# Transformer block: pooling and gated-recurrence mixer, then MLP, seven-product matmuls

A Trainium2 kernel in Tile, and a series of changes to it. Each change is traced through the code, then its result is given.

The kernel takes 512 tokens of width 2048 through a norm, projections into pooling and recurrence paths, an output mix with residual, a second norm and an MLP of width 8192. TensorE does the main matrix products on fp32 operands split into two F32R parts, hi and lo, and the output mix and the MLP use a seven-product block scheme many of whose operands are sums of blocks. The output mix runs 28 slots, mslots; the lists that mplan has for a slot m mostly prepare the operands of later slots, and evac_half moves the banks oa and og into the row tiles. Most of the prepared operands live in the pool pairs, tag "pp", with six slots, and the mixer's working tiles live in the pool hg, which late_pools closes in step 6 to open yp and tp2. Tile derives the waits between conflicting accesses from the recorded reads and writes of each tile, so the order in which the code issues accesses fixes which value each reader gets.

## The inputs

The reference program's inputs, by name, type and shape:

~~~text
x: float32 [1, 512, 2048]
w_in: float32 [1, 2048, 5120]
pool_w: float32 [1, 4, 256, 256]
pool_b: float32 [1, 4, 256]
pool_scale: float32 [1, 1024]
lb_logits: float32 [2, 1024]
hgrn_norm_w: float32 [1, 1024]
w_out: float32 [1, 2048, 2048]
norm_mix_pre: float32 [1, 2048]
norm_mix_post: float32 [1, 2048]
norm_mlp_pre: float32 [1, 2048]
norm_mlp_post: float32 [1, 2048]
w_mlp_in: float32 [1, 2048, 8192]
w_mlp_out: float32 [1, 8192, 2048]
~~~

## The kernel

This version passes the check below. Parts that the changes do not touch are left out, as marked.

~~~python
from contextlib import ExitStack
import concourse.bass as bass
import concourse.tile as tile
from concourse import mybir
from concourse.masks import make_identity
from concourse._compat import with_exitstack
F32 = mybir.dt.float32
F32R = mybir.dt.float32r
U32 = mybir.dt.uint32
AF = mybir.ActivationFunctionType
ALU = mybir.AluOpType
AX = mybir.AxisListType
PSUM = bass.MemoryType.PSUM
P = 128
T = 512
NT = T // P
D = 2048
DFF = 8192
HW = 1024
EPS = 1e-6
PAD = 16
LEVELS = (1, 2, 4, 8, 16, 32, 64)
# ... lines 23 to 43 left out
):
# ... lines 45 to 48 left out
    const = ctx.enter_context(tc.tile_pool(name="const", bufs=1))
    small = ctx.enter_context(tc.tile_pool(name="small", bufs=2))
    pairs = ctx.enter_context(tc.tile_pool(name="pairs", bufs=6))
    wraw = ctx.enter_context(tc.tile_pool(name="wraw", bufs=2))
    wspl = ctx.enter_context(tc.tile_pool(name="wspl", bufs=2))
    dram = ctx.enter_context(tc.tile_pool(name="dram", bufs=1, space=bass.MemoryType.DRAM))
    psg_pool = tc.tile_pool(name="psg", bufs=4, space=PSUM)
    psg = psg_pool.__enter__()
    pss_pool = tc.tile_pool(name="pss", bufs=4, space=PSUM)
    pss = pss_pool.__enter__()
    hg = tc.tile_pool(name="hg", bufs=1)
    hgp = hg.__enter__()
    late = {}
    def junk_tile(shape, name, kind=F32):
        if "tp2" in late:
            return late["tp2"].tile(shape, kind, tag="junk", bufs=1, name=name)
        return hgp.tile(shape, kind, tag="junk", bufs=2, name=name)
    x2_dram = dram.tile([T, D], F32, name="x2_dram")
    h1_dram = dram.tile([DFF // 512, 2, P, 4, 256], F32, name="h1_dram")
    mix_dram = dram.tile([2, 2, 2, P, 4, 256], F32, name="mix_dram")
    sum_dram = {(n2, i, e): dram.tile([P, 4, 512], F32, name=f"ws{n2}{i}{e}")
                for n2 in range(2) for e in range(2) for i in (5, 6, 4, 7)}
    ident = const.tile([P, P], F32, name="ident")
    make_identity(nc, ident)
    ones = const.tile([P, P], F32, name="ones")
    nc.gpsimd.memset(ones, 1.0)
    ones_r = hgp.tile([P, P], F32R, name="ones_r")
    nc.vector.tensor_copy(ones_r, ones)
    masks = {}
    for m in LEVELS[:-2]:
        nb = 64 // m
        mk = hgp.tile([P, nb, m], F32, tag="mask_all", name=f"mask{m}")
# ... lines 81 to 85 left out
        masks[m] = hgp.tile([P, 16 // m, m], F32, name=f"qmask{m}")
        for r in range(0, P, 32):
            nc.gpsimd.tensor_copy(masks[m][r:r + 32], mk[r:r + 32, r // (2 * m):(r + 32) // (2 * m)])
    near_id = hgp.tile([P, 32], F32, name="near_id")
# ... lines 90 to 92 left out
    for w in (2, 4, 8, 16):
        e = hgp.tile([P, w], F32, name=f"edge{w}")
# ... lines 95 to 98 left out
    vec = const.tile([P, 72], F32, name="vec")
    nc.sync.dma_start(vec, vecs)
    neg_hnw = const.tile([P, 8], F32, name="neg_hnw")
    nc.gpsimd.tensor_scalar(out=neg_hnw, in0=vec[:, 32:40], scalar1=-1.0, scalar2=None, op0=ALU.mult)
    eps_t = const.tile([P, 1], F32, name="eps_t")
    nc.vector.memset(eps_t, 4.0 * EPS)
    warm = const.tile([P, 1], F32, name="warm")
    nc.scalar.activation(out=warm, in_=ones[:, 0:1], func=AF.Sqrt)
    def vcol(nm, i):
        return vec[:, voff[nm] + i:voff[nm] + i + 1]
    def vcols(nm, n):
        return vec[:, voff[nm]:voff[nm] + n]
    def rsqrt_tiny(dst, m_ap, n):
        s = small.tile([P, n], F32, name="rs_s")
        nc.scalar.activation(out=s, in_=m_ap, func=AF.Sqrt)
        nc.vector.reciprocal(out=dst, in_=s)
        t = small.tile([P, n], F32, name="rs_t")
# ... lines 116 to 119 left out
    def mean_eps(dst, ss, n):
        nc.vector.tensor_scalar(out=dst, in0=ss, scalar1=1.0 / n, scalar2=EPS, op0=ALU.mult, op1=ALU.add)
    def row_bcast(dst, col):
# ... lines 123 to 126 left out
        else:
            parts, left = [small.tile([P, NT], F32R, name=f"rb_c{k}") for k in range(2)], ones_r
# ... lines 129 to 135 left out
        ps = pss.tile([P, T], F32, tag="s", name="rb_ps")
# ... lines 137 to 139 left out
    class Clock:
        def __init__(self):
            self.tasks = []
        def add(self, gen, wait=0):
            self.tasks.append([wait, gen])
        def tick(self):
            for tk in list(self.tasks):
# ... lines 147 to 153 left out
        def drain(self):
            while self.tasks:
                self.tick()
# ... lines 157 to 161 left out
    def w_dma(pieces=1):
        g = w_dma_gen(pieces)
        if pieces > 1:
            return g
        next(g, None)
    def w_dma_gen(pieces):
# ... lines 168 to 174 left out
        raw = wraw.tile([P, 4, 512], F32, tag="raw", name=f"wr{i}")
# ... lines 176 to 178 left out
        for k in range(0, 4, n):
            nc.sync.dma_start(raw[:, k:k + n, :], src[:, k:k + n, :])
            yield
    def plain_block(n2, a, b, e):
        return w_out[2 + e if a == 1 else e, 2 * n2 + b - 1]
    def flat_block(t):
        return t.rearrange("p a b -> p (a b)")
    def sum_steps(n2):
        for i, src, plus in ((5, (1, 1), (1, 2)), (6, 5, (2, 2)), (4, 6, (2, 1)), (7, (2, 2), (1, 2))):
            for e in range(2):
# ... lines 189 to 193 left out
    def all_sums():
        for n2 in range(2):
            yield from sum_steps(n2)
    weight_sums = all_sums()
    def w_split_gen(pieces):
# ... lines 199 to 205 left out
        hi = wspl.tile([P, 4, 512], F32R, tag="hi", name=f"wh{i}")
        lo = wspl.tile([P, 4, 512], F32R, tag="lo", name=f"wl{i}")
# ... lines 208 to 216 left out
    def w_split(pieces=2):
        for _ in w_split_gen(pieces):
            pass
    def new_pair(nm):
        t = pairs.tile([P, 2, 4, 512], F32R, tag="pp", name=nm)
        return t[:, 0], t[:, 1]
# ... lines 223 to 230 left out
    def first_block(banks, act, w, kt):
        (ah, al), (wh, wl) = act, w
        for oi, (l, r) in enumerate(((wh, ah), (wh, al), (wl, ah))):
            for j in range(4):
                nc.tensor.matmul(banks[j], l[:, kt, j * P:(j + 1) * P], r[:, kt, :], start=oi == 0, stop=False)
    def block(bank, act, w, j, w_stationary, first, last, kts=range(4)):
        (ah, al), (wh, wl) = act, w
        js = slice(j * P, (j + 1) * P)
# ... lines 239 to 248 left out
    def new_banks(name):
        return [psg.tile([P, 512], F32, tag="g", name=f"{name}_{j}") for j in range(4)]
# ... lines 251 to 339 left out
    NC = DFF // 512
    xT = [new_pair(f"xT{u}") for u in range(4)]
    ss_x = const.tile([P, NT, 2], F32, name="ss_x")
    rstd1 = const.tile([P, NT], F32, name="rstd1")
    rbc = const.tile([P, T], F32, name="rbc")
    xts = []
    for u in range(4):
        xt = hgp.tile([P, NT, 512], F32, tag=("Q", "K", "V", "ST")[u], name=f"xt{u}")
# ... lines 348 to 357 left out
    for k in range(2):
        xr = pairs.tile([P, 2, D], F32, tag="pp", name=f"xrow{k}")
        for t in range(2):
            x_rows.append(xr[:, t])
    def load_rows(*ts):
        for t in ts:
            nc.sync.dma_start(x_rows[t], x2d[t * P:(t + 1) * P, :])
    def keep_warm(n):
        ps = pss.tile([P, P], F32, tag="s", name="warm_ps")
        for _ in range(n):
            nc.tensor.matmul(ps, ident, ones, start=True, stop=True)
# ... lines 369 to 379 left out
    def norm1():
# ... lines 381 to 384 left out
        ssr = small.tile([P, NT], F32, name="ssr")
# ... lines 386 to 389 left out
    lbv = hgp.tile([P, 8], F32, name="lbv")
    nomlb = hgp.tile([P, 8], F32, name="nomlb")
    omlb = hgp.tile([P, 8], F32, name="omlb")
    def lower_bound_task():
        mx = small.tile([P, 8], F32, name="lb_mx")
        e0 = small.tile([P, 8], F32, name="lb_e0")
        e1 = small.tile([P, 8], F32, name="lb_e1")
        nc.vector.tensor_tensor(out=mx, in0=vcols("lb0", 8), in1=vcols("lb1", 8), op=ALU.max)
        nc.vector.tensor_tensor(out=e0, in0=vcols("lb0", 8), in1=mx, op=ALU.subtract)
        nc.vector.tensor_tensor(out=e1, in0=vcols("lb1", 8), in1=mx, op=ALU.subtract)
        nc.scalar.activation(out=e0, in_=e0, func=AF.Exp)
        nc.scalar.activation(out=e1, in_=e1, func=AF.Exp)
        nc.vector.tensor_tensor(out=e1, in0=e0, in1=e1, op=ALU.add)
        nc.vector.reciprocal(out=e1, in_=e1)
        nc.vector.tensor_tensor(out=lbv, in0=e0, in1=e1, op=ALU.mult)
        nc.vector.tensor_scalar(out=omlb, in0=lbv, scalar1=-1.0, scalar2=1.0, op0=ALU.mult, op1=ALU.add)
        nc.vector.tensor_scalar(out=nomlb, in0=omlb, scalar1=-1.0, scalar2=None, op0=ALU.mult)
        yield 1
    MX = {}
    def mixed_room(nm):
        MX[nm] = pairs.tile([P, 2, 8, 256], F32R, tag="pp", name=f"mx{nm}")
    def mixed(i, e):
        nm, h = {(1, 0): ("12a", 0), (2, 0): ("12a", 1), (4, 0): ("4", 0), (4, 1): ("4", 1),
                 (1, 1): ("12b", 0), (2, 1): ("12b", 1)}[i, e]
        return MX[nm][:, :, 4 * h:4 * h + 4]
# ... lines 415 to 420 left out
    def pool_chunk(c, tags):
        st = {}
        UW = PAD + T
        def evac(j, bank):
            if j == 0:
                st["U"] = hgp.tile([P, 4, UW], F32, tag=tags[0], name=f"pu{c}")
                nc.gpsimd.memset(st["U"][:, :, 0:PAD], 0.0)
                st["pw"] = hgp.tile([P, 2, 2, 256], F32, tag="ST", name=f"pw{c}")
# ... lines 429 to 433 left out
        def task():
            U = st["U"]
# ... lines 436 to 439 left out
            A = hgp.tile([P, 4, UW], F32, tag=tags[1], name=f"pa{c}")
            B = hgp.tile([P, 4, UW], F32, tag=tags[2], name=f"pb{c}")
            def add(dst, src, sh, lo, sl):
                nc.vector.tensor_tensor(out=dst[:, sl, lo:], in0=src[:, sl, lo:], in1=src[:, sl, lo - sh:UW - sh],
                                        op=ALU.add)
# ... lines 445 to 451 left out
            pw = hgp.tile([P, 2, 2, 2, 256], F32R, tag="K", name=f"ps{c}")
# ... lines 453 to 457 left out
            def split(g, sl, s):
                nc.scalar.copy(out=dh, in_=s[:, sl, PAD:])
                nc.vector.tensor_tensor(out=dl, in0=s[:, sl, PAD:], in1=dh.bitcast(F32), op=ALU.subtract)
            def maps(g):
                for o in range(2):
                    ps = pss.tile([P, 512], F32, tag="s", name="pps")
# ... lines 464 to 508 left out
    class Hgrn:
        def __init__(self, c):
            self.c = c
        def evac_f(self, j, bank):
            if j == 0:
                self.F = hgp.tile([P, 4, T], F32, tag="F", name=f"F{self.c}")
            nc.vector.tensor_tensor(out=self.F[:, j, :], in0=bank, in1=rbc, op=ALU.mult)
        def gates(self):
            self.K = hgp.tile([P, 4, T], F32, tag="K", name=f"K{self.c}")
# ... lines 518 to 528 left out
        def evac_q(self, j, bank):
            if j == 0:
                self.Q = hgp.tile([P, 4, T], F32, tag="Q", name=f"Q{self.c}")
# ... lines 532 to 534 left out
        def evac_v(self, t, bank):
            if t == 0:
                self.V = hgp.tile([P, NT, 512], F32, tag="V", name=f"V{self.c}")
            nc.scalar.activation(out=self.V[:, t, :], in_=bank, func=AF.Copy, scale=rstd1[:, t:t + 1])
        def evac_g(self, t, bank):
            if t == 0:
                self.G = hgp.tile([P, NT, 512], F32, tag="K", name=f"G{self.c}")
            nc.scalar.activation(out=self.G[:, t, :], in_=bank, func=AF.Sigmoid, scale=rstd1[:, t:t + 1])
        def scores(self):
            F, Q, K = self.F, self.Q, self.K
            self.ST = hgp.tile([P, 4, NT, P], F32, tag="ST", name=f"ST{self.c}")
            self.near = hgp.tile([P, 4, NT, 32], F32, tag="near", name=f"near{self.c}")
            pr = hgp.tile([P, 4, T], F32, tag="V", name=f"pr{self.c}")
            def near_sums(pr, n):
                ps = pss.tile([P, 4, NT, n], F32, tag="s", name="cps")
# ... lines 550 to 576 left out
        def level(self, m):
            Q, K = self.Q, self.K
# ... lines 579 to 582 left out
            for h in range(4):
                if h % nh == 0:
                    tiles.append(pss.tile([P, nh, NT, nb, i], F32, tag="s", name="lps"))
# ... lines 586 to 605 left out
        def merge_near(self, m, src):
            dst = self.near.rearrange("p h w (b two i) -> p (h w) b two i", two=2, i=m)
            nc.vector.copy_predicated(dst[:, :, :, 1, :],
                                      masks[m].bitcast(U32).unsqueeze(1).to_broadcast([P, 16, 16 // m, m]), src)
        def place_near(self):
            for r in range(0, P, 32):
                rs = slice(r, r + 32)
                nc.gpsimd.tensor_copy(self.ST[rs, :, :, rs].rearrange("p h w t -> p (h w) t"),
                                      self.near[rs].rearrange("p h w t -> p (h w) t"))
        def decay(self, m, hs):
            NB = (hs.stop - hs.start) * T // (2 * m)
# ... lines 617 to 624 left out
        def states(self):
            self.S = []
            kts = {}
            for h in range(5):
                if h < 4:
                    tp = pss.tile([P, NT, P], F32, tag="s", name="ktps")
                    for w in range(3):
                        nc.tensor.transpose(out=tp[:, w, :], in_=self.K[:, h, w * P:(w + 1) * P], identity=ident)
                    kts[h] = hgp.tile([P, 3, P], F32, tag="KT", bufs=2, name="kt")
                    nc.scalar.copy(out=kts[h], in_=tp[:, 0:3, :])
                if h:
                    g = h - 1
                    kv = pss.tile([P, NT, P], F32, tag="s", name="kvps")
# ... lines 638 to 640 left out
                    S = hgp.tile([P, 3, P], F32, tag=f"S{g}", name=f"S{self.c}_{g}")
                    nc.vector.tensor_copy(S[:, 0, :], kv[:, 0, :])
                    for w in (1, 2):
                        nc.vector.scalar_tensor_tensor(out=S[:, w, :], in0=S[:, w - 1, :],
                                                       scalar=self.F[:, g, w * P + 127:w * P + 128],
                                                       in1=kv[:, w, :], op0=ALU.mult, op1=ALU.add)
                    self.S.append(S)
                yield 1
        def outputs(self):
            c = self.c
            ssh = small.tile([P, 4, NT], F32, name="ssh")
            for h in range(4):
                hs = slice(h * P, (h + 1) * P)
                po = pss.tile([P, NT, P], F32, tag="s", name="po")
# ... lines 655 to 659 left out
                nc.vector.tensor_tensor(out=self.G[:, :, hs], in0=po, in1=self.G[:, :, hs], op=ALU.mult)
                sq = junk_tile([P, 512], "junk")
                nc.scalar.activation(out=sq.rearrange("p (w e) -> p w e", e=P), in_=self.G[:, :, hs], func=AF.Square)
                nc.vector.tensor_reduce(out=ssh[:, h, :], in_=sq.rearrange("p (w e) -> p w e", e=P),
                                        axis=AX.X, op=ALU.add)
                yield 1
            rh = small.tile([P, 4, NT], F32, name="rh")
# ... lines 667 to 674 left out
            for h in range(4):
                ps = pss.tile([P, 512], F32, tag="s", name="ops")
                for w in range(NT):
                    nc.tensor.transpose(out=ps[:, w * P:(w + 1) * P], in_=self.G[:, w, h * P:(h + 1) * P],
                                        identity=ident)
                g = vcol("hnw", 4 * c + h)
                if c == 0:
                    a = mixed(1, 0)
                    nc.scalar.activation(out=a[:, 0, h], in_=ps[:, 0:256], func=AF.Copy, scale=g)
                    nc.vector.scalar_tensor_tensor(out=a[:, 1, h], in0=ps[:, 0:256], scalar=g,
                                                   in1=a[:, 0, h].bitcast(F32), op0=ALU.mult, op1=ALU.subtract)
                neg_g = neg_hnw[:, 4 * c + h:4 * c + h + 1]
                if c == 0:
                    stash(c, 0, h, ps, (g, neg_g), self.Q[:, h, :])
                else:
                    for i, scale, ts in ((6, neg_g, slice(0, 256)), (7, g, slice(256, 512))):
                        nc.scalar.activation(out=SR[1][:, TERM[i], h], in_=ps[:, ts], func=AF.Copy, scale=scale)
                    SR["early"] = self.Q[:, :, 0:256]
                    nc.vector.scalar_tensor_tensor(out=self.Q[:, h, 0:256], in0=ps[:, 256:512], scalar=g,
                                                   in1=SR[1][:, TERM[5], h], op0=ALU.mult, op1=ALU.add)
                yield 1
    hgr = [Hgrn(0), Hgrn(1)]
    pe0, pt0 = pool_chunk(0, ("F", "Q", "V"))
# ... lines 698 to 704 left out
    def chain(*gens):
        for g in gens:
            yield from g()
    first = {}
    ss_m = const.tile([P, NT, 4], F32, name="ss_m")
    X, YZ, HI, LO, A = {}, {}, {}, {}, {}
    late["Y"], ring = [], []
    def late_pools():
        clock.drain()
        hg.__exit__(None, None, None)
        yp = ctx.enter_context(tc.tile_pool(name="yp", bufs=2))
        tp2 = ctx.enter_context(tc.tile_pool(name="tp2", bufs=3))
        late["tp2"], late["yp"] = tp2, yp
        late["Y"].append(yp.tile([P, NT, 1024], F32, tag="Y", name="YR"))
        ring.append(yp.tile([P, 2, 2, 4, 256], F32R, tag="Y", name="ring1"))
        YZ[0] = tp2.tile([P, 4, 512], F32, tag="big", bufs=1, name="YZ0")
        late["wpost"] = [tp2.tile([P, 1024], F32, tag="tmp", bufs=4, name=f"wpost{h}") for h in range(2)]
    def load_wpost(h):
        nc.sync.dma_start(late["wpost"][h], norm_mix_post[0:1, h * 1024:(h + 1) * 1024].broadcast_to([P, 1024]))
    def yrow(t, c0, c1):
        k = c0 // 1024
        return late["Y"][k][:, t, c0 - 1024 * k:c1 - 1024 * k]
    def half_root(y, m, ss):
        nc.scalar.activation(out=y, in_=ss, func=AF.Sqrt, scale=4.0 / D, bias=eps_t)
        nc.vector.tensor_scalar(out=m, in0=ss, scalar1=-4.0 / D, scalar2=-4.0 * EPS, op0=ALU.mult, op1=ALU.add)
        nc.vector.reciprocal(out=y, in_=y)
    def row_rstd(t):
        ss = small.tile([P, 1], F32, name="sst")
        m = small.tile([P, 1], F32, name="msq")
        y = small.tile([P, 1], F32, name="rt_y")
        r = small.tile([P, 1], F32, name="rt")
        nc.vector.tensor_reduce(out=ss, in_=ss_m[:, t, :], axis=AX.X, op=ALU.add)
        half_root(y, m, ss)
        nc.vector.scalar_tensor_tensor(out=r, in0=y, scalar=m, in1=y, op0=ALU.mult, op1=ALU.mult)
        nc.vector.scalar_tensor_tensor(out=r, in0=r, scalar=3.0, in1=y, op0=ALU.add, op1=ALU.mult)
        return r
    ss2 = const.tile([P, NT, 2], F32, name="ss2")
    rstd2 = const.tile([P, NT], F32, name="rstd2")
    def rows_rstd(t0):
        ss = small.tile([P, 2], F32, name="sst2")
        m = small.tile([P, 2], F32, name="msq2")
        y = small.tile([P, 2], F32, name="rt_y2")
        r = small.tile([P, 2], F32, name="rt2")
        nc.vector.tensor_reduce(out=ss, in_=ss_m[:, t0:t0 + 2, :], axis=AX.X, op=ALU.add)
        half_root(y, m, ss)
        nc.vector.tensor_tensor(out=r, in0=y, in1=y, op=ALU.mult)
# ... lines 751 to 753 left out
    def load_xr(i):
        xr = pairs.tile([P, 2, D], F32, tag="pp", name=f"xr{i}")
        for k in range(2):
            t = 2 * i + k
            nc.sync.dma_start(xr[:, k], x2d[t * P:(t + 1) * P, :])
            late["xr", t] = xr[:, k]
    def residual(t, us=range(4)):
        for u in us:
            cs = slice(u * 512, (u + 1) * 512)
            yv = yrow(t, cs.start, cs.stop)
            nc.vector.scalar_tensor_tensor(out=yv, in0=yv, scalar=late["rt", t // 2 * 2][t % 2],
                                           in1=late["xr", t][:, cs], op0=ALU.mult, op1=ALU.add)
    def keep_x2(t, hs=(0, 1)):
        n_out = (2, 2, 1, 0)[t]
        for h in hs:
            dst = out2d if h >= 2 - n_out else x2_dram
            nc.sync.dma_start(dst[t * P:(t + 1) * P, h * 1024:(h + 1) * 1024], late["Y"][h][:, t])
    def norm2_task():
        for group in (((0, 1), (0, 0)), ((1, 1), (1, 0)), ((2, 1), (3, 1)), ((2, 0),), ((3, 0),)):
            for t, h in group:
                yv = late["Y"][h][:, t]
                nc.scalar.activation(out=yv, in_=yv, func=AF.Square, accum_out=ss2[:, t, h:h + 1])
            yield 1
        ssr = small.tile([P, NT], F32, name="ssr")
        nc.vector.tensor_reduce(out=ssr, in_=ss2, axis=AX.X, op=ALU.add)
        mean_eps(ssr, ssr, D)
        rsqrt_tiny(rstd2, ssr, NT)
        yield from row_bcast(rbc, rstd2)
        late["rbc2"] = True
    NP = DFF // 1024
    ORDER = (1, 2, 5, 3, 6, 7, 4)
# ... lines 785 to 793 left out
    def w_block(g, a, b, q):
        if g < NP:
            return w_mlp_in[2 * (a - 1) + q, 2 * g + b - 1]
        return w_mlp_out[2 * (g - NP) + a - 1, 2 * q + b - 1]
    def load_x(x):
        if x < 4 * NP:
            nc.sync.dma_start(X[x % 3], w_block(x // 2, 1, 1, x % 2))
    def load_yz(n):
        if n < len(yz_blocks):
            nc.sync.dma_start(YZ[n % 2], w_block(*yz_blocks[n]))
    def split_gen(k):
# ... lines 805 to 817 left out
        if more:
            def add():
                nc.gpsimd.dma_start(raw, w_block(g, *more, q), accum_op=ALU.add)
            if k == 1:
                held.append(add)
            else:
                add()
# ... lines 825 to 829 left out
    def w_split_all(k):
        for _ in split_gen(k):
            pass
    def begin_x(x):
        X[x] = wraw.tile([P, 4, 512], F32, tag="raw", name=f"X{x}")
        load_x(x)
    def new_act(i, pool=None, tag="pp"):
        A[i] = (pool or pairs).tile([P, 2, 8, 256], F32R, tag=tag, name=f"a{i}")
    def split_in(i, q, src, neg=False):
        a = A[i][:, :, 4 * q:4 * q + 4]
        if neg:
            nc.scalar.activation(out=a[:, 0], in_=src, func=AF.Copy, scale=-1.0)
            nc.vector.scalar_tensor_tensor(out=a[:, 1], in0=src, scalar=-1.0, in1=a[:, 0].bitcast(F32),
                                           op0=ALU.mult, op1=ALU.subtract)
# ... lines 844 to 846 left out
    def to_sum(dst, src, op):
        nc.vector.tensor_tensor(out=dst, in0=dst, in1=src, op=op)
    RM = {}
    def raw_in(tp, kh, q):
        if (tp, kh) == (2, 2):
            if q not in RM:
                RM[q] = tp2.tile([P, 4, 256], F32, tag="tmp", bufs=4, name=f"A22{q}")
            return RM[q]
        return RM[tp, kh][:, 4 * q:4 * q + 4]
    def feed_in(tp, u, engine):
        dst = raw_in(tp, 1 + u // 2, u % 2)
        for k2 in range(2):
            ps = pss.tile([P, 2, 256], F32, tag="s", name="fps")
            for k in range(2):
                c = u * 512 + (2 * k2 + k) * P
                for t in range(2):
                    nc.tensor.transpose(out=ps[:, k, t * P:(t + 1) * P],
                                        in_=yrow(2 * tp - 2 + t, c, c + P), identity=ident)
            g0 = u * 4 + 2 * k2
            if engine == "act":
                for k in range(2):
                    nc.scalar.activation(out=dst[:, 2 * k2 + k], in_=ps[:, k], func=AF.Copy,
                                         scale=vcol("mpre", g0 + k))
            else:
                gain = vec[:, voff["mpre"] + g0:voff["mpre"] + g0 + 2].unsqueeze(2).to_broadcast([P, 2, 256])
                nc.vector.tensor_tensor(out=dst[:, 2 * k2:2 * k2 + 2], in0=ps, in1=gain, op=ALU.mult)
    SR = {}
    def load_terms(e, *terms):
        for i in terms:
            nc.sync.dma_start(SR[e][:, TERM[i]], mix_dram[e, *{7: (0, 1), 5: (1, 1), 6: (0, 0), 3: (1, 0)}[i]])
    TERM = {7: 0, 5: 1, 6: 2, 3: 3}
    def new_terms(e):
        SR[e] = pairs.tile([P, 4, 4, 256], F32, tag="pp", name=f"terms{e}")
    def add_term(e, i, j):
        nc.vector.tensor_tensor(out=SR[e][:, TERM[i]], in0=SR[e][:, TERM[i]], in1=SR[e][:, TERM[j]], op=ALU.add)
    def split_into(a, src, neg=False):
        if neg:
            nc.scalar.activation(out=a[:, 0], in_=src, func=AF.Copy, scale=-1.0)
            nc.vector.scalar_tensor_tensor(out=a[:, 1], in0=src, scalar=-1.0, in1=a[:, 0].bitcast(F32),
                                           op0=ALU.mult, op1=ALU.subtract)
        else:
            nc.scalar.copy(out=a[:, 0], in_=src)
            nc.vector.tensor_tensor(out=a[:, 1], in0=src, in1=a[:, 0].bitcast(F32), op=ALU.subtract)
    def split_plain(i):
        split_into(mixed(i, 1), SR[1][:, TERM[{1: 6, 2: 3, 4: 5}[i]]], i != 2)
    S, sums_made = {}, [0]
    def split_sum(n2, i, e):
        k = sums_made[0] % 2
        sums_made[0] += 1
        S[n2, i, e] = ring[-1][:, k]
        split_into(S[n2, i, e], SR[e][:, TERM[i]], i == 7)
    def first_sums():
        new_terms(0)
        load_terms(0, 7, 5, 6, 3)
        yield 3
        for i, j in ((5, 7), (7, 6), (6, 5), (3, 6)):
            add_term(0, i, j)
            yield 1
        ring.append(pairs.tile([P, 2, 2, 4, 256], F32R, tag="pp", name="ring0"))
        for i in (5, 3):
            split_sum(0, i, 0)
            yield 1
    first["sums"] = first_sums
    mslots = [(0, i, e) for e in range(2) for i in ORDER]
    mslots += [(1, i, e) for i in ORDER for e in range(2)]
    n_mix = len(mslots)
    def load_mix(m):
        n2, i, e = mslots[m]
        src = plain_block(n2, *{1: (1, 1), 2: (2, 1), 3: (2, 2)}[i], e) if i < 4 else sum_dram[n2, i, e]
        nc.sync.dma_start(MW[(m + 1) % 3], src)
    def mix_split_gen(m):
        if m >= n_mix:
            yield from split_gen(m - n_mix)
            return
        raw, hi, lo = MW[(m + 1) % 3], HI[m % 2], LO[m % 2]
        for h in range(2):
            ks = slice(2 * h, 2 * h + 2)
            nc.scalar.copy(out=hi[:, ks, :], in_=raw[:, ks, :])
            nc.vector.tensor_tensor(out=lo[:, ks, :], in0=raw[:, ks, :], in1=hi[:, ks, :].bitcast(F32),
                                    op=ALU.subtract)
            if h == 0:
                yield
        if m + 3 < n_mix:
            if m != 7:
                load_mix(m + 3)
        elif m >= n_mix - 2:
            load_x(m - n_mix + 2)
        else:
            load_yz(0)
    MW = {}
    def begin_mix(q):
        MW[1 - q] = X[1 - q] = wraw.tile([P, 4, 512], F32, tag="raw", name=f"X{1 - q}")
        if q == 0:
            MW[2] = hgp.tile([P, 4, 512], F32, tag="F", name="MZ")
            load_mix(0)
            load_mix(1)
        else:
            load_mix(2)
    behind["dma"] = [lambda: begin_mix(0), lambda: begin_mix(1)]
    def first_mix_split():
        HI[0] = wspl.tile([P, 4, 512], F32R, tag="hi", name="mh0")
        LO[0] = wspl.tile([P, 4, 512], F32R, tag="lo", name="ml0")
        return mix_split_gen(0)
    behind["split"] = [first_mix_split]
    clock.add(lower_bound_task(), 14)
    for ci, c in enumerate(proj_order):
        if c == G1:
            clock.add(first["sums"](), 5)
        gemm_group(f"pj{c}", xT, c not in (V0, V1, G0, G1), evacs[c],
                   feeder=feed_x if ci == 0 else None)
        if c == U0:
# ... lines 958 to 964 left out
    HI[1] = wspl.tile([P, 4, 512], F32R, tag="hi", name="mh1")
    LO[1] = wspl.tile([P, 4, 512], F32R, tag="lo", name="ml1")
    oa, og = ([psg.tile([P, 512], F32, tag="g", name=f"o{nm}{h}") for h in range(2)] for nm in "ag")
    def products_mix(m, hook):
        n2, i, e = mslots[m]
        bank = oa if i in (1, 6, 7, 4) else og
        hi, lo = HI[m % 2], LO[m % 2]
        a = S[n2, i, e] if i in (5, 3, 6, 7) else mixed(i, e)
        begins, ends_ = i in (1, 2, 5) and (n2 == 0 or e == 0), n2 == 0 or e == 1
        for h in range(2):
            for kt in range(4):
                ah, al_ = (a[:, k, kt, h * P:(h + 1) * P] for k in range(2))
                for oi, (l, r) in enumerate(((ah, hi), (ah, lo), (al_, hi))):
                    nc.tensor.matmul(bank[h], l, r[:, kt, :], start=begins and kt == 0 and oi == 0,
                                     stop=ends_ and kt == 3 and oi == 2, skip_group_check=True)
            hook(h)
    def evac_half(m, h):
        n2, i, e = mslots[m]
        if n2 and e == 0:
            return
        bank = (oa if i in (1, 6, 7, 4) else og)[h]
        tp, b = {1: (1, 1), 2: (1, 1), 5: (2, 2), 3: (1, 2), 6: (1, 2), 7: (2, 2), 4: (2, 1)}[i]
        t, n = 2 * tp - 2 + h, 2 * n2 + b - 1
        yv = yrow(t, n * 512, (n + 1) * 512)
        second = n2 == 0 and e == 1
        src = bank
        if i in (1, 5, 3, 4) and not second:
            if m == 3:
                nc.vector.tensor_copy(yv, bank)
                return
            if i != 4 or n2 == 0:
                nc.scalar.copy(out=yv, in_=bank)
                return
        else:
            nc.vector.tensor_tensor(out=yv, in0=yv, in1=bank, op=ALU.subtract if i in (6, 7) else ALU.add)
            src = yv
        if (n2, e) == (0, 0) or (second and i not in (2, 6, 7, 4)):
            return
        def square_of():
            junk = junk_tile([P, 512], "junk")
            nc.scalar.activation(out=junk, in_=src, func=AF.Square, accum_out=ss_m[:, t, n:n + 1])
        if h == 0 or m == n_mix - 1:
            square_of()
        else:
            squares.append(square_of)
        wp = late["wpost"][n2][:, (b - 1) * 512:b * 512]
        def weigh():
            nc.vector.tensor_tensor(out=yv, in0=src, in1=wp, op=ALU.mult)
        if n2 and i == 4:
            weighs.insert(h, weigh)
        else:
            weighs.append(weigh)
    weighs, squares = [], []
    def run_weighs(most=8):
        for _ in range(min(most, len(weighs))):
            weighs.pop(0)()
    def yx_room():
        yx = pairs.tile([P, 2, 2048], F32, tag="pp", name="YX")
        X[2], YZ[1] = (yx[:, h].rearrange("p (a b) -> p a b", a=4) for h in range(2))
        RM[1, 1] = yx[:, 0].rearrange("p (a b) -> p a b", a=8)
        load_yz(1)
    def ru_room():
        ru = pairs.tile([P, 2, 8, 256], F32, tag="pp", name="RU")
        RM[2, 1], RM[1, 2] = ru[:, 0], ru[:, 1]
    def rstd_of(t0):
        late["rt", t0] = rows_rstd(t0)
    def begin_mixing():
        late["Y"].append(pairs.tile([P, NT, 1024], F32, tag="pp", name="YL"))
        new_terms(1)
        load_terms(1, 5, 3)
    def second_rooms():
        late_pools()
        MW[2] = YZ[0]
        load_mix(10)
        load_wpost(0)
    def second_terms():
        mixed_room("12b")
        split_plain(1)
        split_plain(2)
        add_early()
    def sum_step(*args):
        return lambda: split_sum(*args)
    def add_step(*args):
        return lambda: add_term(1, *args)
    def add_early():
        t = SR[1][:, TERM[6]]
        nc.vector.tensor_tensor(out=t, in0=t, in1=SR.pop("early"), op=ALU.add)
    def keep_early():
        nc.gpsimd.dma_start(SR[1][:, TERM[5]], SR["early"])
    def seventh_sum():
        nc.gpsimd.dma_start(SR[1][:, TERM[7]], SR[1][:, TERM[6]], accum_op=ALU.add)
    mplan = {
        0: ([begin_mixing], []),
        3: ([sum_step(0, 6, 0)], []),
        4: ([sum_step(0, 7, 0)], []),
        5: ([seventh_sum], [lambda: split_plain(4), keep_early]),
        6: ([second_terms, second_rooms], []),
        7: ([add_step(3, 6)], []),
        8: ([sum_step(0, 5, 1)], []),
        9: ([sum_step(0, 3, 1), lambda: load_wpost(1)], []),
        10: ([sum_step(0, 6, 1)], []),
        11: ([sum_step(0, 7, 1)], []),
        14: ([sum_step(1, 5, 0)], []),
        15: ([sum_step(1, 5, 1)], []),
        19: ([sum_step(1, 3, 0)], []),
        20: ([lambda: load_xr(0), sum_step(1, 3, 1)], []),
        21: ([sum_step(1, 6, 0)], []),
        22: ([sum_step(1, 6, 1)], []),
        23: ([sum_step(1, 7, 0)], []),
        24: ([sum_step(1, 7, 1), run_weighs, yx_room], []),
        25: ([lambda: load_xr(1), lambda: rstd_of(0)], [lambda: residual(0, (0, 1)), lambda: residual(1, (0, 1))]),
        26: ([lambda: new_act(1)], [lambda: residual(0, (2, 3)), lambda: residual(1, (2, 3)), ru_room]),
# ... lines 1077 to 1080 left out
    def split_first(k2):
        ks = slice(2 * k2, 2 * k2 + 2)
        src, a = raw_in(1, 1, 0)[:, ks], A[1][:, :, ks]
        nc.scalar.copy(out=a[:, 0], in_=src)
        nc.vector.tensor_tensor(out=a[:, 1], in0=src, in1=a[:, 0].bitcast(F32), op=ALU.subtract)
    for m in range(n_mix):
        before, amid = mplan.get(m, ([], []))
        def mhook(h):
            if m < n_mix - 1:
                evac_half(m, h)
            if h == 0:
                for f in amid:
                    f()
            if m == n_mix - 1:
                evac_half(m, h)
            for _ in range((2 - 2 * h) if m in (3, 4) else 1):
                clock.tick()
        for _ in mix_split_gen(m + 1):
            pass
        for f in squares:
            f()
        squares.clear()
        if 11 < m < n_mix - 4:
            run_weighs(1 if m < 14 else 2)
        for f in before:
            f()
        products_mix(m, mhook)
    tp2, yp = late["tp2"], late["yp"]
    PA, PG = og, oa
    def spl(i, q, tp, kh, neg=False):
        return lambda: split_in(i, q, raw_in(tp, kh, q), neg)
    def acc(dst, src, op, q):
        return lambda: to_sum(raw_in(*dst, q), raw_in(*src, q), op)
    def s7(q):
        return acc((1, 1), (2, 1), ALU.subtract, q)
    def s1(q):
        return acc((2, 1), (2, 2), ALU.subtract, q)
    def s2(q):
        return lambda: nc.vector.tensor_tensor(out=raw_in(2, 1, q), in0=raw_in(2, 2, q), in1=raw_in(1, 1, q),
                                               op=ALU.add)
    def s3(q):
        return acc((1, 2), (2, 1), ALU.subtract, q)
    def feed_step(tp, u, engine):
        return lambda: feed_in(tp, u, engine)
    tmp = {}
    def new_tmp(i):
        tmp[i] = tp2.tile([P, 4, 256], F32, tag="tmp", bufs=4, name=f"t{i}")
    def new_pm():
        PM.extend(pss.tile([P, 512], F32, tag="s", name=f"pm{h}") for h in range(2))
    def keep_pm():
        new_tmp("next")
        for h in range(2):
            nc.scalar.copy(out=tmp["next"][:, 2 * h:2 * h + 2], in_=PM[h].rearrange("p (a b) -> p a b", a=2))
    PM = []
    plan = {
        0: ([], [run_weighs, lambda: rstd_of(2), feed_step(1, 2, "act"), feed_step(1, 3, "dve")]),
        1: ([lambda: new_act(2), spl(2, 0, 1, 2)], [lambda: residual(2)]),
        2: ([spl(2, 1, 1, 2)], [lambda: residual(3), lambda: held.pop(0)(), lambda: clock.add(norm2_task(), 2)]),
        3: ([], [feed_step(2, 0, "act"), feed_step(2, 1, "act")]),
        4: ([feed_step(2, 2, "act"), feed_step(2, 3, "act"), s7(0), s1(0), new_pm],
# ... lines 1141 to 1191 left out
    def run_ends():
        for e in list(ends):
            if next(e, "end") == "end":
                ends.remove(e)
# ... lines 1196 to 1200 left out
        def half(banks, s_):
            if s_ is None:
                return banks[h].rearrange("p (a b) -> p a b", a=2)
            return banks[h][:, :, s_ * 256:(s_ + 1) * 256]
        def add(j, banks, sign=ALU.add, parts=(0, 1)):
            t = tmp[j][:, 2 * h:2 * h + 2]
            for s_ in (parts if wide else (None,)):
                nc.vector.tensor_tensor(out=t, in0=t, in1=half(banks, s_), op=sign)
        def take(j, banks):
            nc.scalar.copy(out=tmp[j][:, 2 * h:2 * h + 2], in_=half(banks, 0 if wide else None))
            if wide:
                add(j, banks, parts=(1,))
# ... lines 1213 to 1248 left out
    M = {}
    n_in = 14 * NP
    last_in = n_in - 14
    def begin_out(d):
        if d == 1:
            M["r"] = pairs.tile([P, 2, 2, 4, 256], F32, tag="pp", name="r")
            load_r(0)
        elif d == 3:
            M["12"] = pairs.tile([P, 2, 2, 4, 256], F32R, tag="pp", name="o12")
            AO[1], AO[2] = M["12"][:, 0], M["12"][:, 1]
        elif d == 5:
            t = pairs.tile([P, 2, 2, 4, 256], F32R, tag="pp", name="o53")
            AO[5], AO[3] = t[:, 0], t[:, 1]
        elif d == 7:
            M["y1"] = yp.tile([P, 2, D], F32, tag="Y", name="YT1")
        elif d == 9:
            M["y2"] = pairs.tile([P, 2, D], F32, tag="pp", name="YT2")
        elif d == 11:
            t = pairs.tile([P, 2, 2, 4, 256], F32R, tag="pp", name="o67")
            AO[6], AO[7] = t[:, 0], t[:, 1]
        elif d == 13:
            t = yp.tile([P, 2, 2, 4, 256], F32R, tag="Y", name="o4")
            AO[4] = t[:, 0]
    AO = {}
    def load_r(p):
        if p < NP:
            for h in range(2):
                nc.sync.dma_start(M["r"][:, h].rearrange("p a j t -> p a (j t)"),
                                  h1_dram[2 * p + h].rearrange("a p j t -> p a (j t)"))
    def r_block(tp, kh):
        return M["r"][:, kh - 1, tp - 1]
    def split_a(i, src):
        a = AO[i]
        nc.scalar.copy(out=a[:, 0], in_=src)
        nc.vector.tensor_tensor(out=a[:, 1], in0=src, in1=a[:, 0].bitcast(F32), op=ALU.subtract)
    SO = {}
    def sum_a(dst, a, b, op):
        if dst not in SO:
            SO[dst] = tp2.tile([P, 4, 256], F32, tag="tmp", bufs=4, name=f"S{dst}")
        nc.vector.tensor_tensor(out=SO[dst], in0=a if a is not None else SO[1 - dst],
                                in1=b if b is not None else SO[1 - dst], op=op)
# ... lines 1290 to 1315 left out
    for k in range(n_in):
# ... lines 1317 to 1338 left out
        if k == n_first - 1:
# ... lines 1340 to 1342 left out
            psm_pool = tc.tile_pool(name="psm", bufs=1, space=PSUM, reuse_waits="tile")
            psm = psm_pool.__enter__()
            ps_in = [psm.tile([P, 2, 512], F32, name=f"ps{q}") for q in range(4)]
            PA, PG = ps_in[2:4], ps_in[0:2]
    psm_pool.__exit__(None, None, None)
    pso_pool = tc.tile_pool(name="pso", bufs=1, space=PSUM, reuse_waits="tile")
    pso = pso_pool.__enter__()
    al = [pso.tile([P, 2, 512], F32, name=f"al{q}") for q in range(2)]
    ga = [pso.tile([P, 2, 512], F32, name=f"ga{q}") for q in range(2)]
# ... lines 1352 to 1361 left out
    TARGET = {1: (1, 1, 1), 2: (1, 1, 1), 5: (2, 2, 1), 3: (1, 2, 1), 6: (1, 2, -1), 7: (2, 2, -1), 4: (2, 1, 1)}
    FIRST, LAST = (1, 5, 3, 4), (2, 6, 7, 4)
    def y_rows(t):
        return M["y1" if t < 2 else "y2"][:, t % 2]
# ... lines 1366 to 1387 left out
    def square(t, n):
        junk = junk_tile([P, 512], "junk")
        nc.scalar.activation(out=junk, in_=y_rows(t)[:, n * 512:(n + 1) * 512], func=AF.Square,
                             accum_out=ss_m[:, t, n:n + 1])
    def run_later():
        for f in later:
            f()
        later.clear()
    later = []
    def add_scaled(t, c0, src, factor):
        y = y_rows(t)[:, c0:c0 + 1024]
        for part, at in src:
            nc.scalar.activation(out=y[:, at], in_=part, func=AF.Copy, scale=factor)
        nc.gpsimd.dma_start(out2d[t * P:(t + 1) * P, c0:c0 + 1024], y, accum_op=ALU.add)
    def tail(k):
        rt = {}
        def cols(n):
            return slice(n * 512, (n + 1) * 512)
        def src(t, n):
            return M["yw", n][:, t % 2] if n in (0, 2) else y_rows(t)[:, cols(n)]
        def add_bank(t, n):
            y = y_rows(t)[:, cols(n)]
            nc.vector.tensor_tensor(out=y, in0=y, in1=al[n // 2][t % 2], op=ALU.add)
        def weigh(t, n):
            nc.vector.tensor_tensor(out=M["yw", n][:, t % 2], in0=y_rows(t)[:, cols(n)], in1=M["wpost"][:, cols(n)],
                                    op=ALU.mult)
        def whole(t, n):
            nc.vector.scalar_tensor_tensor(out=y_rows(t)[:, cols(n)], in0=src(t, n), scalar=rt[t],
                                           in1=M["xs", t][:, cols(n)], op0=ALU.mult, op1=ALU.add)
        def store(t, n0, n1, queue):
            cs = slice(n0 * 512, n1 * 512)
            queue.dma_start(out2d[t * P:(t + 1) * P, cs], y_rows(t)[:, cs])
        def rows_of(h, kts):
            return [(h, kt) for kt in kts]
# ... lines 1422 to 1456 left out
    def load_xs(t, tl):
        M["xs", t] = tl
        w = D if t == 3 else D // 2
        nc.sync.dma_start(tl[:, 0:w], x2_dram[t * P:(t + 1) * P, 0:w])
    def flat(tl):
        return tl.rearrange("p a b c -> p (a b c)")
    base = len(slots) - 14
    steps = []
    for k in range(n_in, len(slots) - 2):
        g, i, q = slots[k]
        assert (g - NP, i) in ready
        if k == base:
            pso_pool.__exit__(None, None, None)
            pso = ctx.enter_context(tc.tile_pool(name="psl", bufs=1, space=PSUM, reuse_waits="tile"))
            al = [[pso.tile([P, 512], F32, name=f"la{q}{h}") for h in range(2)] for q in range(2)]
            ga = [pso.tile([P, 2, 512], F32, name=f"lg{q}") for q in range(2)]
# ... lines 1473 to 1483 left out
        elif d == 4:
# ... lines 1485 to 1487 left out
            for n in (0, 2):
                M["yw", n] = tp2.tile([P, 2, 512], F32, tag="tmp", bufs=4, name=f"yw{n}")
# ... lines 1490 to 1501 left out
_INS = ['x', 'w_in', 'pool_w', 'pool_b', 'pool_scale', 'lb_logits', 'hgrn_norm_w', 'w_out',
        'norm_mix_pre', 'norm_mix_post', 'norm_mlp_pre', 'norm_mlp_post', 'w_mlp_in', 'w_mlp_out']
def kernel(**inputs):
# ... lines 1505 to 1509 left out
    for name in _INS:
# ... lines 1511 to 1516 left out
        args.append(nc.dram_tensor(f"in_{name}", a.shape, mybir.dt.from_np(a.dtype), kind="ExternalInput").ap())
# ... lines 1518 to 1520 left out
    for name, a in (("x_t", x_t), ("vecs", np.ascontiguousarray(np.concatenate(cols).T))):
        arrays[f"in_{name}"] = a
        args.append(nc.dram_tensor(f"in_{name}", a.shape, mybir.dt.from_np(a.dtype), kind="ExternalInput").ap())
    args.append(nc.dram_tensor("out_0", (1, T, D), F32, kind="ExternalOutput").ap())
# ... lines 1525 to 1529 left out
~~~

## The check

Each version is built for the chip and then run in the instruction-level simulator with its race detector on. The run must end, and the outputs must be finite and agree with the reference within bounds. A version can fail by a data race (a PSUM bank conflict among them), a semaphore race, a deadlock, NaN or inf, wrong values, a read of memory that it has not written, or a refusal by the build. The simulator fills memory that was never written with NaN and refuses most reads of bytes that still belong to an earlier tile. Tile gives a tile its slot at its first write; tiles of one tag take their slots in the order in which the code first writes them, while other ready work may be reordered; a deadlock over slots is found when the kernel is built.

## Change 1, to the kernel above

This one passes the check and is taken as given; some later changes start from it.

~~~diff
--- before.py
+++ after.py
@@ -1048,7 +1048,7 @@
         return lambda: add_term(1, *args)
     def add_early():
         t = SR[1][:, TERM[6]]
-        nc.vector.tensor_tensor(out=t, in0=t, in1=SR.pop("early"), op=ALU.add)
+        nc.vector.tensor_tensor(out=t, in0=t, in1=SR["early"], op=ALU.add)
     def keep_early():
         nc.gpsimd.dma_start(SR[1][:, TERM[5]], SR["early"])
     def seventh_sum():
~~~

## Change 2, to the kernel above

~~~diff
--- before.py
+++ after.py
@@ -1039,9 +1039,8 @@
         load_wpost(0)
     def second_terms():
         mixed_room("12b")
+        split_plain(2)
         split_plain(1)
-        split_plain(2)
-        add_early()
     def sum_step(*args):
         return lambda: split_sum(*args)
     def add_step(*args):
~~~

The change swaps the two split_plain calls in second_terms and removes its call to add_early. Two things are to be checked: whether SR[1][:, TERM[6]] holds every addend it needs when add_step(3, 6) and sum_step(0, 6, 1) read it, and whether mixed(1, 1) and mixed(2, 1) are both filled before products_mix reads them in the new order.

outputs stores in TERM[6] only the scaled first 256 columns of ps, with neg_g. seventh_sum reads that term and adds it to TERM[7]; keep_early puts the sum of 5 and 7 into TERM[5]. The addition of that sum into TERM[6] was add_early's line, `out=t, in0=t, in1=SR.pop("early")`, called at the end of second_terms. For e = 0, first_sums makes the same addition as (6, 5) before (3, 6). With the call gone, step 7 adds a bare TERM[6] into TERM[3]. Steps 9 and 10 split both into S[0, 3, 1] and S[0, 6, 1], read at m = 10 and 11; steps 20 and 22 split them again for m = 21 and 23.

mixed(1, 1) is half 0 of mx12b and mixed(2, 1) is half 1. Both are written in step 6 from TERM[6] and TERM[3], and m = 7 and 8 read them, so the swap is harmless.

The damage spreads: `begins` holds only for i in (1, 2, 5), so the wrong product of i = 6 stays in oa beneath 7 and 4, which fill rows 256 to 511. The output is finite and wrong.

Verdict: it gives wrong values.

Result: the version gave wrong values.

~~~text
output 0 (1, 512, 2048): relative error 5.811e-01 (under 2e-2 is asked for); farthest at (0, 486, 1167): 4.529217720031738 for -2.2829978466033936
~~~

## Change 3, on top of change 1

~~~diff
--- before.py
+++ after.py
@@ -894,7 +894,8 @@
         k = sums_made[0] % 2
         sums_made[0] += 1
         S[n2, i, e] = ring[-1][:, k]
-        split_into(S[n2, i, e], SR[e][:, TERM[i]], i == 7)
+        src = SR["early"] if (n2, i, e) == (0, 5, 1) else SR[e][:, TERM[i]]
+        split_into(S[n2, i, e], src, i == 7)
     def first_sums():
         new_terms(0)
         load_terms(0, 7, 5, 6, 3)
~~~

The change makes split_sum take its source for (0, 5, 1) from SR["early"] instead of SR[1][:, TERM[5]]. Two things are to be checked: whether SR["early"] holds the values that keep_early puts in TERM[5], for all four heads, and whether the self.Q bytes behind that view still belong to it when mplan step 8 runs, after late_pools in step 6.

SR["early"] is the view `self.Q[:, :, 0:256]`. outputs writes g times ps[:, 256:512] plus TERM[5] into it for each h from 0 to 3, and keep_early copies the whole view into TERM[5] in step 5. add_early only reads it. The new source therefore has the same values for all four heads.

Q is a tile of hgp. In step 6 second_rooms calls late_pools, which closes hg, opens yp and tp2 and appends ring1, from yp, to ring. Per partition, pairs takes 96 KiB, wraw 16 and wspl 32; hg's tags Q, K, V, F and ST take 40 or more, yp 32 and tp2 at least 24. That is 240 KiB against the roughly 208 usable on the Trainium skill's SBUF page, so the late pools are cut from bytes that hg gives back.

In step 8 sums_made is 4, so k is 0, and `nc.scalar.copy(out=a[:, 0], in_=src)` is the first write of ring1. It needs a slot there, the slot needs hg's tiles released, and Q is released only after its last readers, the first of which is this copy. The copy waits for itself.

Verdict: it deadlocks.

Result: the version deadlocked.

~~~text
DeadlockException: Deadlock detected!
  line 1526, in kernel: with tile.TileContext(nc) as tc:
~~~

## Change 4, on top of change 1

~~~diff
--- before.py
+++ after.py
@@ -1057,10 +1057,9 @@
         0: ([begin_mixing], []),
         3: ([sum_step(0, 6, 0)], []),
         4: ([sum_step(0, 7, 0)], []),
-        5: ([seventh_sum], [lambda: split_plain(4), keep_early]),
+        5: ([seventh_sum], [lambda: split_plain(4), keep_early, sum_step(0, 5, 1)]),
         6: ([second_terms, second_rooms], []),
         7: ([add_step(3, 6)], []),
-        8: ([sum_step(0, 5, 1)], []),
         9: ([sum_step(0, 3, 1), lambda: load_wpost(1)], []),
         10: ([sum_step(0, 6, 1)], []),
         11: ([sum_step(0, 7, 1)], []),
~~~

The change moves sum_step(0, 5, 1) from the start of mplan step 8 into the middle of step 5, after keep_early, so ring[-1] is ring0 rather than ring1. Two things are to be checked: whether the half of ring0 it writes is no longer needed by S[0, 6, 0], and whether ring0's longer life leaves pairs a "pp" slot for mx12b.

first_sums makes two sums and steps 3 and 4 make two more, so in step 5 sums_made is 4 and k is 0. Half 0 of ring0 last held S[0, 6, 0], which products_mix reads at m = 4; S[0, 7, 0], read at m = 5, is in half 1. The write waits for the matmuls of m = 4, so no needed value is lost.

At step 6 the six "pp" slots hold YL, the left half of the output rows; mx12a, read again at m = 14 and 16; mx4, read up to m = 27; terms0, read by `sum_step(1, 7, 0)` in step 23; terms1, read in step 24; and ring0. Of these, only ring0 had an end before mx12b is needed, at m = 5. Now m = 9 reads S[0, 5, 1] from it.

split_plain(1) makes the first write of mx12b in step 6 and waits for ring0. ring0 waits for the matmuls of m = 9. Those start og afresh, so they wait for evac_half(8, h) to read og, and that waits for the matmuls of m = 8. These read mixed(2, 1), which lies in mx12b. Seven tiles need six slots, and the circle is closed.

Verdict: it deadlocks.

Result: the version deadlocked.

~~~text
DeadlockException: Deadlock detected!
Tile mx12b_4206 (needed by I-4207, InstActivation from kernel.py::884) is waiting for a slot of tag 'pp' of pool 'pairs' (bufs=6); all of that tag's slots are held by YL_3912, mx12a_655, mx4_604, ring0_3834, terms0_3727, terms1_3913.
If the tiles on a line above must be live at the same time, raise bufs= for their tag or give some of them another tag.
  line 1524, in kernel: with tile.TileContext(nc) as tc:
~~~
